# A change to a kernel

A Trainium2 kernel in raw Bass. Each change is traced through the code before it is run; then its result is given, and at the end why.

## The inputs

From the reference program:

~~~python
D_MODEL = 1024
BATCH = 1
SEQ = 256
DEPTH = 1
N_HEADS = 16
HEAD_DIM = 64
ATTN_WIDTH = N_HEADS * HEAD_DIM
KV_LATENT = 128
IDX_HEADS = 8
IDX_DIM = 64
TOPK_MAX = 256
Q_BLOCK = 128
RNN_WIDTH = 1024
RNN_BLOCKS = 16
RNN_BLOCK_DIM = RNN_WIDTH // RNN_BLOCKS
CONV_WIDTH = 4
LRU_C = 8.0
NORM_EPS = 1e-6
SPLITS = (ATTN_WIDTH, KV_LATENT, IDX_HEADS * IDX_DIM, IDX_DIM, IDX_HEADS, ATTN_WIDTH, RNN_WIDTH, RNN_WIDTH, 2 * D_MODEL)
IN_WIDTH = sum(SPLITS)
ROPE_THETA = 500000.0
MLA_HEADS = 8
MLA_NOPE = 64
MLA_ROPE = 32
MLA_V = 64
KV_LORA = 4 * MLA_V
Q_LORA = 3 * KV_LORA
ATTN_Q_BLOCK = 128
MOBA_HEADS = 8
MOBA_HD = 64
MOBA_ROT = MOBA_HD // 4
MOBA_BLOCK = 256
MOBA_TOPK = 3
MOBA_Q_CHUNK = 32
N_GROUPS = 4
EXPERTS_PER_GROUP = 8
N_EXPERTS = N_GROUPS * EXPERTS_PER_GROUP
EXPERT_TOPK = 2
EXPERT_FF = 256
EXPERT_BLOCK = 256
IN_WIDTH_2 = sum(IN_SPLITS)
_drawn_inputs = setup_inputs
def setup_inputs(seed=0):
    out = dict(first_inputs(seed))
    for name, value in second_inputs(seed + 1).items():
        if name != "x":
            out[name + "_2"] = value
    return out
def setup_inputs(seed=0):
    import zlib
    import numpy as np
    out = dict(_drawn_inputs(seed))
    spreads = {}
    factors = {'b_merge': 8.0,
     'kv_norm_gain': 8.0,
     'idx_ln_bias': 3.736,
     'conv_b': 2.815,
     'b_rg_a': 30.679,
     'b_rg_x': 8.0,
     'attn_norm_2': 7.525,
     'q_norm_2': 8.0,
     'kv_norm_2': 6.637,
     'b_router_group_2': 64.0,
     'final_norm_2': 21.599,
     'ffn_norm_2': 8.0,
     'b_router_expert_2': 21.76}
    for name, (base, spread) in spreads.items():
        noise = np.random.default_rng([zlib.crc32(name.encode()), seed]).standard_normal(out[name].shape)
        drawn = base * np.exp(spread * noise) if base else spread * noise
        out[name] = jnp.asarray(drawn.astype(out[name].dtype))
    for name, factor in factors.items():
        out[name] = (out[name] * factor).astype(out[name].dtype)
    return out
~~~

## The kernel

This version passes the check below. Parts that the changes do not touch are left out, as marked.

~~~python
import numpy as np
import concourse.bass as bass
from concourse import mybir
from contextlib import ExitStack
F32 = mybir.dt.float32
F32R = mybir.dt.float32r
I32 = mybir.dt.int32
U32 = mybir.dt.uint32
ACT = mybir.ActivationFunctionType
ALU = mybir.AluOpType
AX = mybir.AxisListType
P = 128
T = 256
NT = T // P
D = 1024
DC = D // P
# ... lines 17 to 20 left out
IDXH, IDXD = 8, 64
# ... lines 22 to 25 left out
ROPE, MROT = 32, 16
QL, KL = 768, 256
QC, KC = QL // P, KL // P
MLA_SCALE = float((HD2 + ROPE) ** -0.5)
MOBA_SCALE = float(HD2 ** -0.5)
NG, EPG = 4, 8
NE = NG * EPG
FF = 256
SLOTS = 2 * T
WIN = 64
CAUSAL = P + T
UNIT = 1024
RING = 6
# ... lines 39 to 45 stand in the diff
    ("cq", [2, 4, 6], "act"), ("ckv2", [2], "act"), ("qb", [2, 4], "act"), ("kb", [2, 4], "act"),
    ("vb", [4, 4], "act"), ("uq", [2, 4, 6, 8], "dve"), ("ukvk", [1, 1], "act"),
    ("ukvv", [1, 1], "act"), ("gates", [2, 4, 6, 8, 10, 12, 14, 16], "act"),
    ("omoba", [1, 2, 3, 4], "dve"), ("omla", [1, 2, 3, 4], "dve"), ("out2", [2, 4, 6, 8], "dve"),
]
FILL0, UNIT0, UNITS_AT, RELEASE = {}, {}, [], []
_u = 0
for _name, _ends, _eng in PLAN:
    FILL0[_name], UNIT0[_name] = len(UNITS_AT), _u
# ... lines 55 to 63 left out
NORMS = [(8, D), (1, LAT), (1, 1), (8, D), (8, D), (6, QL), (2, KL), (8, D), (8, D)]
N_X, N_CKV, N_KIDX, N_FIN1, N_ATT2, N_CQ, N_CKV2, N_FFN, N_OUT = range(9)
SQ0 = [sum((c + 1) // 2 for c, _ in NORMS[:k]) for k in range(10)]
NM0 = [sum(c for c, _ in NORMS[:k]) for k in range(10)]
VEC = {}
_c = 0
for _name, _n in [("norm_gain", 8), ("b_merge", 16), ("b_rg_a", 8), ("b_rg_x", 8), ("kv_norm_gain", 1),
                  ("idx_ln_gain", 1), ("idx_ln_bias", 1), ("conv_w", 32), ("conv_b", 8), ("lru_lambda", 8),
# ... lines 72 to 75 left out
NVEC = _c
CST = {}
_c = 0
for _name, _n in [("ident", P), ("mean64", P), ("swap", P), ("before", P), ("dist", CAUSAL),
# ... lines 80 to 84 left out
def build(nc, x_t, vecs, consts, w_widx, w_rg, w_uk, w_uv, w_kr, w_router, w_dense, w_expert, out):
    ctx = ExitStack()
    with ctx:
        def sb(name, shape, dt=F32):
            return ctx.enter_context(nc.sbuf_tensor(name, shape, dt))
        def sem(name):
            return ctx.enter_context(nc.semaphore(name))
# ... lines 92 to 98 left out
        hT = sb2("hT", [P, DC, T])
# ... lines 100 to 102 left out
        wkr = sb2("wkr", [P, DC, 2 * ROPE])
        big = sb2("big", [P, 18 * 1024 + 512])
        vec = sb("vec", [P, NVEC])
        cst = sb("cst", [P, NCST])
        xT = sb("xT", [P, DC, T])
        wrt = sb("wrt", [P, DC, NG + NE])
        wu = sb("wu", [P, 2 * UNIT])
        root = sb("root", [P, T])
        rinv = sb("rinv", [P, T])
# ... lines 112 to 116 left out
        th = sb("th", [P, 2, 2 * T])
# ... lines 118 to 128 left out
        K = 1024
# ... lines 130 to 133 left out
        PT = at(attn, 4 * CAUSAL, 2, CAUSAL)
        qT = at(big, 0, 8, T)
        oT = qT
        xr = at(big, 2 * K, 8, T + CONV)
        la = at(big, 2 * K, 8, T)
        u = at(big, 5 * K - 512, 8, T)
        ra = at(big, 7 * K - 512, 8, T)
        ib = at(big, 9 * K - 512, 8, T)
        sg = at(big, 11 * K - 512, 8, T)
# ... lines 143 to 148 stand in the diff
        zc = at(small, K, 2, T)
        kiT = at(small, K + 512, T)
        cT = at(small, K + 768, T)
        widx = at(small, 2 * K + 256, 2, IDXH)
        kk = at(small, K, 2, T)
        v1 = [at(small, 0, H1 * HD1), at(small, 2 * K + 512, H1 * HD1)]
        score = at(small, 3 * K + 512, CAUSAL)
        Dm = at(small, 4 * K, CAUSAL)
        top8 = at(small, 4 * K + 512, 2, 8)
        sq1 = at(small, 2 * K + 512, 2, T)
# ... lines 159 to 193 left out
        early = {6: wu[:], 7: attn[:, 0:2 * UNIT], 8: big[:, 16 * K + 512:18 * K + 512],
                 9: scr.rearrange("p c t -> p (c t)"), 10: hT.rearrange("p c t -> p (c t)"),
                 11: big[:, 9 * K:11 * K]}
        rt = at(small, K, 1024)
        def V(name, i=0, n=1):
            return vec[:, VEC[name] + i:VEC[name] + i + n]
        def C(name, n, i=0):
            return cst[:, CST[name] + i:CST[name] + i + n]
        ident, ones = C("ident", P), V("ones", 0, P)
        D0, D1, L0, L1, TB, QB, OB, UB = [ctx.enter_context(nc.psum_tensor(n, [P, 512], F32))
                                          for n in ("D0", "D1", "L0", "L1", "TB", "QB", "OB", "UB")]
        DB, LB = [D0, D1], [L0, L1]
        arrived = [sem(f"panel_arrived_{i}") for i in range(DRING)]
# ... lines 207 to 213 stand in the diff
        unit_done, panel_used = sem("unit_done"), sem("expert_panel_used")
        rel = {"act": sem("bank_released_by_act"), "dve": sem("bank_released_by_dve")}
        sq, ssq, rooted, rinvd, normed = [sem(n) for n in ("squared", "sumsq_ready", "rooted", "rinv_ready", "normed")]
        tanhd = sem("tanh_ready")
        vstep, astep = sem("vector_step"), sem("scalar_step")
        mean_ready, centered, kidx_ready, widx_mm, widx_ready = [sem(n) for n in (
            "mean_ready", "centered", "kidx_ready", "widx_matmul", "widx_ready")]
        idx_mm, idx_relu, idx_acc = sem("idx_scores"), sem("idx_relu"), sem("idx_accumulated")
# ... lines 222 to 239 left out
        hi_of["htok"], lo_of["htok"] = sem("htok_rounded"), sem("htok_rest_ready")
# ... lines 241 to 248 left out
        def r32(ap):
            return bass.AP(rounded[ap.tensor.name], ap.offset, ap.ap)
        def dense_unit(n):
            return ring[:, (n // 2) % DRING, (n % 2) * UNIT:(n % 2 + 1) * UNIT]
        def hi_unit(n):
            return ring[:, DRING + (n % HI_UNITS) // 2, (n % 2) * UNIT:(n % 2 + 1) * UNIT]
        def expert_slot(p):
            return (p + DRING - 2) % RING
        def freed(eng, f):
            eng.wait_ge(rel[RELEASE[f]], RELEASED[f])
        def kept(eng, stage, i):
            freed(eng, FILL0[stage] + i)
        def filled(eng, stage, i):
            f = FILL0[stage] + i
            if eng is rounding["engine"]:
                rounding["advance"](UNITS_AT[f] + HI_UNITS)
            eng.wait_ge(unit_done, UNITS_AT[f])
            return DB[f % 2]
# ... lines 267 to 286 left out
        def expert_banks(b):
            return (D0, D1)[b], (TB, L1)[b], (QB, L0)[b], (OB, UB)[b]
        def o_bank(m):
            return (UB, OB)[m % 2]
        rounding = {"engine": None, "advance": None}
        def x1_src(eng, stage):
            def src(c, w):
                kept(eng, stage, c // 2)
                return xT[:, c:c + w, :]
            return src
        def x3_src(eng):
            def src(c, w):
                eng.wait_ge(comb, c // 2 + 1)
                return xT[:, c:c + w, :]
            return src
        block = ctx.enter_context(nc.Block())
        @block.sync
# ... lines 304 to 313 stand in the diff
            for p in range(1, DRING):
                panel(p, w_dense[p])
            sp_.dma_start(wrg, w_rg.rearrange("p (a c t) -> p a c t", a=2, c=8)).then_inc(s_in["wrg"], 16)
            sp_.dma_start(wuk, w_uk.rearrange("p (c t) -> p c t", c=8)).then_inc(s_in["wuk"], 16)
            sp_.dma_start(wuv, w_uv.rearrange("p (c t) -> p c t", c=16)).then_inc(s_in["wuv"], 16)
            sp_.dma_start(wkr[:], w_kr.rearrange("p (c t) -> p c t", c=DC)).then_inc(s_in["wkr"], 16)
            sp_.dma_start(wrt[:], w_router.rearrange("p (c t) -> p c t", c=DC)).then_inc(s_in["wrt"], 16)
            laps = DENSE_PANELS // DRING
            with sp_.Fori(1, laps) as lap:
                for slot in range(DRING):
                    sp_.wait_ge(unit_done, lap * (2 * DRING) + (2 * slot + 2 - 2 * DRING))
                    sp_.dma_start(ring[:, slot, :], w_dense[bass.ds(lap * DRING + slot, 1)].rearrange(
                        "a p n -> p (a n)")).then_inc(arrived[slot], 16)
            for p in range(laps * DRING, DENSE_PANELS):
                sp_.wait_ge(unit_done, 2 * (p - DRING) + 2)
                panel(p % DRING, w_dense[p])
            def early_panel(p):
                sp_.dma_start(early[p], w_expert[p - 1]).then_inc(early_arrived[p], 16)
            def expert(p, it=None):
                row = p - (p > UNUSED_PANEL) - 2 * (p > 3 * NE)
                src = w_expert[row] if it is None else w_expert[bass.ds(it * RING + (p - 1), 1)].rearrange(
                    "a p n -> p (a n)")
                sp_.dma_start(ring[:, expert_slot(p), :], src).then_inc(earrived[expert_slot(p)], 16)
            sp_.wait_ge(o_mm, H1 + 2 * H2)
            for p in (6, 7, 8):
                early_panel(p)
            for p in range(RING):
                if p != UNUSED_PANEL:
# ... lines 342 to 346 left out
                    sp_.wait_ge(unit_done, 2 * last + 2)
                    expert(p)
            sp_.wait_ge(ssq, N_FFN + 1)
            early_panel(9)
            sp_.wait_ge(htok_mm, 4)
            early_panel(10)
            sp_.wait_ge(xs_mm, DC)
            early_panel(11)
            for p in range(2 * RING, 3 * RING):
                sp_.wait_ge(panel_used, p + 1 - 2 * RING)
                expert(p)
            with sp_.Fori(3, 3 * NE // RING) as lap:
                for p in range(RING):
                    sp_.wait_ge(panel_used, lap * RING + (p + 1 - RING))
                    expert(p, lap)
            sp_.wait_ge(panel_used, 3 * NE + 3 - RING)
            expert(3 * NE + 2)
            for c in range(0, DC, 2):
                sp_.wait_ge(normed, NM0[N_OUT] + c + 2)
                sp_.dma_start(out[:, c * T:(c + 2) * T].rearrange("p (c t) -> p c t", c=2),
                              hT[:, c:c + 2, :]).then_inc(stored, 16)
            sp_.wait_ge(stored, 16 * (DC // 2))
        @block.tensor
        def _(pe):
            mm = nc.tensor.matmul
            seen = [0]
            def unit(n):
                if n >= seen[0]:
                    pe.wait_ge(lo_ready, n + 1)
                    seen[0] = n + 1
                return hi_unit(n), dense_unit(n)
            def mm3(out_, w, x, ws, xs_, start, stop):
                for m, (i, j) in enumerate(((0, 0), (0, 1), (1, 0))):
                    last = mm(out_, r32(w[i][ws]), r32(x[j][xs_]), start=start and m == 0, stop=stop and m == 2)
                return last
            def open_bank(stage, i):
                f = FILL0[stage] + i
                if f >= 2:
                    freed(pe, f - 2)
                return DB[f % 2]
            def chunk(stage, c, src, kc=DC, split=None, per=2):
                bank = open_bank(stage, c // 2) if c % 2 == 0 else DB[(FILL0[stage] + c // 2) % 2]
                w = unit(UNIT0[stage] + c)
                dst = bank[:, (c % 2) * T:(c % 2 + 1) * T]
                if split is None:
                    for k in range(kc):
                        last = mm3(dst, w, src, np.s_[:, k * P:(k + 1) * P], np.s_[:, k, :], k == 0, k == kc - 1)
                else:
                    for k in range(kc):
                        if k % per == 0:
                            pe.wait_ge(hi_of[split], k // per + 1)
                        for i in range(2):
                            mm(dst, r32(w[i][:, k * P:(k + 1) * P]), r32(src[0][:, k, :]),
                               start=(k + i == 0), stop=False)
                    for k in range(kc):
                        if k % per == 0:
                            pe.wait_ge(lo_of[split], k // per + 1)
                        last = mm(dst, r32(w[0][:, k * P:(k + 1) * P]), r32(src[1][:, k, :]),
                                  start=False, stop=(k == kc - 1))
                last.then_inc(unit_done, 1)
            h2 = (scr, hT)
            def sumsq(n, lhs=None, src=scr):
                nch = NORMS[n][0]
                if n:
                    pe.wait_ge(rooted, n)
                for c in range(nch):
                    pe.wait_ge(sq, SQ0[n] + c // 2 + 1)
# ... lines 414 to 439 stand in the diff
                if j >= 2:
                    pe.wait_ge(idx_relu, j - 1)
                lo = IDXD * (j % 2)
                mm(LB[j % 2][:, 0:P], qi[lo:lo + IDXD, j // 2, 0:P], kiT[lo:lo + IDXD, 0:P], start=True, stop=True)
                mm(LB[j % 2][:, P:CAUSAL], qi[lo:lo + IDXD, j // 2, P:T], kiT[lo:lo + IDXD, 0:T],
                   start=True, stop=True).then_inc(idx_mm, 1)
            for c in range(1, 8):
                chunk("xrnn", c, h2)
            def rg_gates(c):
# ... lines 449 to 452 left out
                for g in range(2):
                    last = mm(LB[c % 2][:, g * T:(g + 1) * T], wrg[:, g, c, :], u[:, c, :], start=True, stop=True)
                last.then_inc(gate_mm, 1)
            def values(n):
                if n >= 2:
                    pe.wait_ge(v1_ready, n - 1)
                mm((OB, TB)[n % 2][:, :], cT[:, (n // 2) * P:(n // 2 + 1) * P],
                   wu[:, UNIT + (n % 2) * 512:UNIT + (n % 2 + 1) * 512], start=True, stop=True).then_inc(v1_mm, 1)
            pe.wait_ge(s_in["wrg"], 16)
            pe.wait_ge(s_in["wuv"], 16)
            pe.wait_ge(normed, NM0[N_CKV] + 1)
            for c in range(8):
                chunk("q", c, h2)
# ... lines 466 to 483 left out
            def pv(a, v_of):
# ... lines 485 to 487 left out
                dst = o_bank(a // 2)[HD1 * (a % 2):HD1 * (a % 2 + 1)]
# ... lines 489 to 495 left out
            pe.wait_ge(s_in["wuk"], 16)
# ... lines 497 to 499 left out
            for i in range(H1 + 1):
                m, lo = i // 2, HD1 * (i % 2)
                if i < H1 and i % 2 == 0:
                    if m:
                        pe.wait_ge(kk_ready, m)
                    mm(QB[:, 0:T], wuk[:, m, :], cT, start=True, stop=True).then_inc(kk_mm, 1)
# ... lines 506 to 516 left out
            pe.wait_ge(lo_of["u"], 4)
# ... lines 518 to 537 left out
            def swap(i):
                if i >= 2:
                    pe.wait_ge(rotated, i - 1)
                src = (qb if i < 2 else kb)[:, (i % 2) * 2:(i % 2) * 2 + 2, :]
                mm(LB[i % 2][:, :], C("swap", P), src, start=True, stop=True).then_inc(swap_mm, 1)
# ... lines 543 to 547 left out
            for i in range(2):
                bank = open_bank("vb", i)
            vb_banks = [DB[(FILL0["vb"] + i) % 2] for i in range(2)]
            for k in range(DC):
# ... lines 552 to 555 left out
                if k % 2:
                    last.then_inc(unit_done, 1)
            pe.wait_ge(lo_of["wkr"], 1)
# ... lines 559 to 565 left out
            pe.wait_ge(lo_of["ck"], 1)
            w = unit(UNIT0["ukvk"])
            for m in range(4):
                bank = open_bank("ukvk", m // 2) if m % 2 == 0 else DB[(FILL0["ukvk"] + m // 2) % 2]
# ... lines 570 to 572 left out
            last.then_inc(unit_done, 1)
            w = unit(UNIT0["ukvv"])
            for tt in range(NT):
                bank = open_bank("ukvv", tt)
# ... lines 577 to 579 left out
            last.then_inc(unit_done, 1)
# ... lines 581 to 605 left out
            def half_chunks(stage, src):
                for i in range(4):
                    bank, w = open_bank(stage, i), unit(UNIT0[stage] + i)
# ... lines 609 to 612 left out
                    last.then_inc(unit_done, 1)
            pe.wait_ge(lo_of["ob"], 4)
            half_chunks("omoba", (ob_hi, oB))
            pe.wait_ge(lo_of["oa"], 4)
# ... lines 617 to 620 left out
            pe.wait_ge(s_in["wrt"], 16)
            for k in range(DC):
                pe.wait_ge(normed, NM0[N_FFN] + k + 1)
                last = mm(QB[0:NG + NE, 0:T], wrt[:, k, :], hT[:, k, :], start=(k == 0), stop=(k == DC - 1))
            last.then_inc(rlog_mm, 1)
            def htok_transposes(n):
                if n >= 2:
                    pe.wait_ge(hi_of["htok"], n - 1)
# ... lines 629 to 642 left out
            mm(QB[:, 2 * NE:4 * NE], ones, A, start=True, stop=True).then_inc(cnt_mm, 1)
            for c in range(DC):
                if c >= 2:
                    pe.wait_ge(xs_ready, c - 1)
                for tt in range(NT):
                    if c == 0:
                        pe.wait_ge(selected, tt + 1)
                        pe.wait_ge(lo_of["htok"], 2 * tt + 2)
# ... lines 651 to 696 left out
            def gate_up_step(it, c):
                since(pe, xe_ready, it, c)
                since(pe, act_ready, it, c - 2)
                first = it is None and c < 2
# ... lines 701 to 740 left out
            def ysm_transposes(n):
                if n >= 2:
                    pe.wait_ge(lo_of["ysm"], n - 1)
# ... lines 744 to 747 left out
            def combine(c):
                if c % 2 == 0 and c >= 4:
                    pe.wait_ge(comb, c // 2 - 1)
                for s in range(SLOTS // P):
                    if c % 4 == 0:
                        pe.wait_ge(lo_of["ysm"], c + s + 1)
# ... lines 754 to 759 left out
            pe.wait_ge(lo_of["swt"], 1)
# ... lines 761 to 764 left out
            sumsq(N_OUT)
        @block.scalar
        def _(act):
            A_ = nc.scalar.activation
            taken = [0]
            def advance(n):
                while taken[0] < min(n, DENSE_UNITS):
                    j = taken[0]
                    if j % 2 == 0:
                        act.wait_ge(arrived[(j // 2) % DRING], 16 * (j // 2 // DRING + 1))
                    if j >= HI_UNITS:
                        act.wait_ge(unit_done, j - HI_UNITS + 1)
                    A_(r32(hi_unit(j)), dense_unit(j), ACT.Copy).then_inc(hi_ready, 1)
                    taken[0] += 1
            rounding["engine"], rounding["advance"] = act, advance
            def round_pieces(name, full, hi, wait, pieces=4, per=2):
                for i in range(pieces):
                    wait(i)
                    A_(r32(hi[:, per * i:per * i + per, :]), full[:, per * i:per * i + per, :],
                       ACT.Copy).then_inc(hi_of[name], 1)
            def squares(n, src, dst=scr):
                nch = NORMS[n][0]
                if n and dst is scr:
                    act.wait_ge(ssq, n)
                for c in range(0, nch, 2):
                    w = min(2, nch - c)
                    A_(dst[:, c:c + w, :], src(c, w), ACT.Square).then_inc(sq, 1)
            def rootmean(n):
                act.wait_ge(ssq, n + 1)
                if n:
                    act.wait_ge(rinvd, n)
                act.wait_ge(vstep, 1)
                A_(root[:], UB[:, 0:T], ACT.Sqrt, bias=sp[:, 9, 0:1], scale=1.0 / NORMS[n][1]).then_inc(rooted, 1)
# ... lines 798 to 827 stand in the diff
                   ACT.Copy).then_inc(rel["act"], 1)
            for j in range(IDXH):
                act.wait_ge(idx_mm, j + 1)
                if j >= 2:
                    act.wait_ge(idx_acc, j - 1)
                A_(S[:, j % 2, :], LB[j % 2][:, 0:CAUSAL], ACT.Relu).then_inc(idx_relu, 1)
            conv_in(0)
            for i in range(1, 4):
                conv_in(i)
            def q_in(i):
                bank = filled(act, "q", i)
                A_(qT[:, 2 * i:2 * i + 2, :], bank[:, :].rearrange("p (a b) -> p a b", a=2), ACT.Copy,
                   scale=float(HD1 ** -0.5)).then_inc(rel["act"], 1)
            def rg_tanh(c):
                act.wait_ge(gate_mm, c + 1)
                A_(ra[:, c, :], LB[c % 2][:, 0:T], ACT.Tanh, bias=halfb[:, 16 + c:17 + c], scale=0.5)
                A_(ib[:, c, :], LB[c % 2][:, T:2 * T], ACT.Tanh, bias=halfb[:, 24 + c:25 + c],
                   scale=0.5).then_inc(gates, 1)
            def v1_in(n):
                act.wait_ge(v1_mm, n + 1)
                A_(v1[n // 2][:, (n % 2) * 512:(n % 2 + 1) * 512], (OB, TB)[n % 2][:, :], ACT.Copy).then_inc(v1_ready, 1)
# ... lines 849 to 863 left out
            def decays(c0, c1):
                for c in range(c0, c1):
                    A_(la[:, c, :], ra[:, c, :], ACT.Exp, bias=sp[:, 8, c:c + 1], scale=sp[:, 8, c:c + 1]).then_inc(decay, 1)
                    act.wait_ge(decay, 2 * c + 1)
                    A_(ra[:, c, :], ra[:, c, :], ACT.Tanh, bias=sp[:, 7, c:c + 1], scale=sp[:, 7, c:c + 1]).then_inc(decay, 1)
# ... lines 869 to 880 left out
            def ptcopy(a):
# ... lines 882 to 884 left out
                A_(PT[:, a % 2, :], TB[:, 0:CAUSAL], ACT.Copy).then_inc(pt_ready, 1)
            def half_tanh(f, stage, i):
                bank = filled(act, stage, i)
                if f >= 2:
                    act.wait_ge(rel["dve"], f - 1)
                A_(th[:, f % 2, :], bank[:, :], ACT.Tanh, scale=0.5).then_inc(tanhd, 1)
            def merge_gate(i):
                bank = filled(act, "merge", i)
# ... lines 893 to 897 left out
                last.then_inc(rel["act"], 1)
            for i in range(H1 + 2):
                if i < H1 and i % 2 == 0:
# ... lines 901 to 904 left out
                    A_(kk[:, m % 2, :], QB[:, 0:T], ACT.Copy).then_inc(kk_ready, 1)
# ... lines 906 to 919 left out
            round_pieces("m1", tm, m_hi, lambda i: act.wait_ge(mixed, i + 1))
            advance(UNITS_AT[FILL0["out1"] + 3] + HI_UNITS)
            squares(N_FIN1, x1_src(act, "out1"))
            act.wait_ge(unit_done, UNITS_AT[FILL0["out1"] + 3])
# ... lines 924 to 929 left out
            act.wait_ge(rinvd, N_ATT2)
            A_(root[:], ss2, ACT.Sqrt, bias=sp[:, 9, 0:1], scale=1.0 / D).then_inc(rooted, 1)
            round_pieces("att2", hT, scr, lambda i: act.wait_ge(normed, NM0[N_FIN1] + 2 * i + 2))
            def keep(stage, i, dst, n=2):
                bank = filled(act, stage, i)
                A_(dst, bank[:, :].rearrange("p (a b) -> p a b", a=n), ACT.Copy).then_inc(rel["act"], 1)
            act.wait_ge(unit_done, UNITS_AT[FILL0["aproj"] + 3])
# ... lines 937 to 941 left out
            act.wait_ge(rel["act"], RELEASED[FILL0["ckv2"]])
# ... lines 943 to 948 left out
            round_pieces("cq", cqT, cq_hi, lambda i: act.wait_ge(normed, NM0[N_CQ] + 2 * i + 2), 3)
            round_pieces("ck", ckT, ck_hi, lambda i: act.wait_ge(normed, NM0[N_CKV2] + 2), 1)
            for i in range(2):
                bank = filled(act, "vb", i)
                A_(vb[:, i, :], bank[:, :], ACT.Copy).then_inc(rel["act"], 1)
            advance(UNITS_AT[FILL0["uq"] + 3] + HI_UNITS)
            for i in range(2):
                bank = filled(act, "ukvk", i)
                v = bank[:, :].rearrange("p (a b) -> p a b", a=2)
                A_(kh[0:64, 4 * i:4 * i + 4:2, :], v[0:64], ACT.Copy)
                A_(kh[0:64, 4 * i + 1:4 * i + 4:2, :], v[64:128], ACT.Copy).then_inc(rel["act"], 1)
            for i in range(2):
                bank = filled(act, "ukvv", i)
                A_(vh[:, i, :], bank[:, :], ACT.Copy).then_inc(rel["act"], 1)
            for i in range(2 * H2 + 1):
# ... lines 964 to 966 left out
                if i < 2 * H2:
                    exps(a)
                    if i % 2:
                        g = i // 2
                        bank = filled(act, "gates", g)
                        A_(tg2[:, 2 * g:2 * g + 2, :], bank[:, :].rearrange("p (a b) -> p a b", a=2), ACT.Tanh,
                           scale=0.5).then_inc(rel["act"], 1)
            advance(UNITS_AT[FILL0["omla"] + 3] + HI_UNITS)
            round_pieces("m2", tg2, m2_hi, lambda i: act.wait_ge(mixed, 4 + i + 1))
# ... lines 976 to 978 left out
            for n in range(4):
                act.wait_ge(htok_mm, n + 1)
                piece = np.s_[:, n // 2, (n % 2) * 512:(n % 2 + 1) * 512]
                A_(htok[piece], LB[n % 2][:, :], ACT.Copy).then_inc(htok_ready, 1)
                A_(r32(htok_hi[piece]), LB[n % 2][:, :], ACT.Copy).then_inc(hi_of["htok"], 1)
# ... lines 984 to 989 left out
            for c in range(DC):
                act.wait_ge(xs_mm, c + 1)
                A_(xs[:, c, 0:SLOTS], DB[c % 2][:, :], ACT.Copy).then_inc(xs_ready, 1)
            for s2 in range(2):
                act.wait_ge(swt_mm, s2 + 1)
                A_(SWT[:, 2 * s2:2 * s2 + 2, :], LB[s2][:, :].rearrange("p (a b) -> p a b", a=2),
                   ACT.Copy).then_inc(swt_ready, 1)
            act.wait_ge(offs, 1)
            def gate_tanh(c):
                b = c % 2
                A_(th[0:WIN, b, 0:FF], expert_banks(b)[0][0:WIN, 0:FF], ACT.Tanh, scale=0.5).then_inc(gate_t, 1)
            def act_t(c):
                b = c % 2
                A_(actT[:, b], expert_banks(b)[1][:, 0:2 * P].rearrange("p (a b) -> p a b", a=2)[:, :, 0:WIN],
                   ACT.Copy).then_inc(at_ready, 1)
            def down_keep(c):
                b = c % 2
                A_(ye[:, b, :], expert_banks(b)[2][:, :], ACT.Copy).then_inc(ye_ready, 1)
# ... lines 1008 to 1034 left out
            for n in range(8):
                act.wait_ge(ysm_mm, n + 1)
                A_(r32(ysm_hi[:, n % 4, (n // 4) * 512:(n // 4 + 1) * 512]), LB[n % 2][:, :],
                   ACT.Copy).then_inc(hi_of["ysm"], 1)
# ... lines 1039 to 1041 left out
        def _(pool):
            g = nc.gpsimd
            for n in range(DENSE_UNITS):
                pool.wait_ge(hi_ready, n + 1)
                w = dense_unit(n)
                g.tensor_tensor(r32(w), w, r32(hi_unit(n)).bitcast(F32), ALU.subtract).then_inc(lo_ready, 1)
            for n in range(4):
                pool.wait_ge(hi_of["htok"], n + 1)
                f, h = [a[:, n // 2, (n % 2) * 512:(n % 2 + 1) * 512] for a in (htok, htok_hi)]
                g.tensor_tensor(r32(f), f, r32(h).bitcast(F32), ALU.subtract).then_inc(lo_of["htok"], 1)
            pool.wait_ge(offs, 1)
            pool.wait_ge(padz, 3)
            def stage(c, off):
                g.tensor_copy(xe[:, c % 2], xs[:, :, bass.ds(off, WIN)]).then_inc(xe_ready, 1)
            def stage_step(it, c):
# ... lines 1057 to 1060 left out
                stage(c, off)
            crowded = pool.value_load(rt[0:1, 544:545].bitcast(I32), min_val=0, max_val=1)
            with pool.If(crowded):
                pool.wait_ge(xs_ready, DC)
                with pool.Fori(0, NE // 2) as it:
                    for c in range(2):
                        for j in range(WINDOWS):
                            n = c * WINDOWS + j
                            stage(c, window_offset(pool, it * (2 * WINDOWS) + n))
# ... lines 1070 to 1073 left out
                expert_steps(pool, stage_step)
        @block.vector
        def _(dve):
            v = nc.vector
            count = [0]
            def step(ins):
                count[0] += 1
                ins.then_inc(vstep, 1)
# ... lines 1082 to 1094 stand in the diff
                for i in range(first, first + pieces):
                    dve.wait_ge(hi_of[name], i + 1)
                    f = full[:, per * i:per * i + per, :]
                    v.tensor_tensor(r32(f), f, r32(hi[:, per * i:per * i + per, :]).bitcast(F32),
                                    ALU.subtract).then_inc(lo_of[name], 1)
            def split(name, full, hi, i, per=1):
# ... lines 1101 to 1113 stand in the diff
            v.tensor_scalar(sp[:, 0, :], V("lru_lambda", 0, 8), -1.0, None, ALU.mult).then_inc(sp_step, 1)
            dve.wait_ge(sp_step, 1)
            v.tensor_tensor(sp[:, 1, :], sp[:, 0, :], V("lru_lambda", 0, 8), ALU.max).then_inc(sp_step, 1)
            dve.wait_ge(sp_act, 1)
            v.tensor_scalar(sp[:, 3, :], sp[:, 2, :], 1.0, None, ALU.add).then_inc(sp_step, 1)
            dve.wait_ge(sp_step, 3)
            step(v.tensor_scalar(sp[:, 5, :], sp[:, 3, :], 1.0, None, ALU.is_equal))
            step(stt(sp[:, 6, :], sp[:, 3, :], -1.0, sp[:, 5, :], ALU.add, ALU.add))
            step(v.reciprocal(sp[:, 7, :], sp[:, 6, :]))
            dve.wait_ge(sp_act, 2)
            step(v.tensor_tensor(sp[:, 6, :], sp[:, 4, :], sp[:, 5, :], ALU.add))
            step(v.tensor_tensor(sp[:, 6, :], sp[:, 6, :], sp[:, 2, :], ALU.mult))
            step(v.tensor_tensor(sp[:, 6, :], sp[:, 6, :], sp[:, 7, :], ALU.mult))
# ... lines 1127 to 1134 stand in the diff
            dve.wait_ge(normed, NM0[N_KIDX] + 1)
            v.tensor_scalar(kiT, kiT, V("idx_ln_bias"), None, ALU.add).then_inc(kidx_ready, 1)
            dve.wait_ge(widx_ready, 1)
            dve.wait_ge(s_in["cst"], 16)
            tiles = [(0, P), (P, T)]
            for j in range(IDXH):
                dve.wait_ge(idx_relu, j + 1)
                if j:
                    dve.wait_ge(idx_acc, j)
                for tt, (c0, n) in enumerate(tiles):
                    acc = score[:, c0:c0 + n]
                    last = stt(acc, S[:, j % 2, c0:c0 + n], widx[:, tt, j:j + 1],
                               acc if j else C("causal", n, c0), ALU.mult, ALU.add)
                last.then_inc(idx_acc, 1)
# ... lines 1149 to 1154 left out
            step(v.tensor_scalar(score, score, TAKEN / 2, -BIG, ALU.is_gt, ALU.mult))
            v.tensor_tensor(Dm, score, C("dist", CAUSAL), ALU.add).then_inc(mask_ready, 1)
            dve.wait_ge(padded, 1)
            for c in range(8):
                kept(dve, "xrnn", c // 2)
                step(v.tensor_scalar(u[:, c, :], xr[:, c, 4:4 + T], V("conv_w", 3 * 8 + c), V("conv_b", c),
                                     ALU.mult, ALU.add))
                for t in (2, 1, 0):
                    ins = stt(u[:, c, :], xr[:, c, 1 + t:1 + t + T], V("conv_w", t * 8 + c), u[:, c, :],
                              ALU.mult, ALU.add)
# ... lines 1165 to 1190 left out
            def silu2(f, stage, i, dst):
                bank = DB[(FILL0[stage] + i) % 2]
                dve.wait_ge(tanhd, f + 1)
                stt(dst[:, 2 * i:2 * i + 2, :], th[:, f % 2, :].rearrange("p (a b) -> p a b", a=2), 1.0,
                    bank[:, :].rearrange("p (a b) -> p a b", a=2), ALU.add, ALU.mult).then_inc(rel["dve"], 1)
            dve.wait_ge(mask_ready, 1)
            def lru(i):
                if i == 0:
                    dve.wait_ge(sq_a, 4)
                    stt(lru_m, lru_m, 1.0, ra, ALU.add, ALU.mult).then_inc(m_ready, 1)
# ... lines 1201 to 1209 left out
                elif 8 <= i < 12:
                    c = 2 * (i - 8)
                    kept(dve, "grnn", i - 8)
                    stt(u[:, c:c + 2, :], u[:, c:c + 2, :], 0.5, sr[:, c:c + 2, :]).then_inc(h_ready, 1)
                    dve.wait_ge(h_ready, i - 7)
                    split("u", u, u_hi, i - 8, 2)
            for i in range(H1 + 2):
# ... lines 1217 to 1221 left out
                if i >= 3 and i % 2:
# ... lines 1223 to 1225 left out
                    stt(oT[:, m, :], o_bank(m)[:, 0:T], 0.5, sg[:, m, :]).then_inc(o_ready, 1)
# ... lines 1227 to 1233 left out
            def layer_end(proj_r, proj_a, gate_r, gate_a, out_stage, cut, hi):
                for stage, gate in ((proj_r, gate_r), (proj_a, gate_a)):
                    for i in range(4):
                        bank = filled(dve, stage, i)
                        g = gate[:, 2 * i:2 * i + 2, :]
                        stt(g, g, 1.0, bank[:, :].rearrange("p (a b) -> p a b", a=2), ALU.add,
                            ALU.mult).then_inc(rel["dve"], 1)
                        if gate is gate_a:
                            kept(dve, stage, i)
                            v.tensor_tensor(g, g, gate_r[:, 2 * i:2 * i + 2, :], ALU.add).then_inc(mixed, 1)
                    if gate is gate_a:
                        rest_of(cut, gate_a, hi)
                for i in range(4):
                    bank = filled(dve, out_stage, i)
                    r = xT[:, 2 * i:2 * i + 2, :]
                    stt(r, bank[:, :].rearrange("p (a b) -> p a b", a=2), 0.5, r, ALU.mult,
                        ALU.add).then_inc(rel["dve"], 1)
# ... lines 1251 to 1254 left out
            dve.wait_ge(normed, NM0[N_FIN1])
            v.reciprocal(rinv[:], root[:]).then_inc(rinvd, 1)
            dve.wait_ge(rinvd, N_FIN1 + 1)
            dve.wait_ge(ssq, N_ATT2 + 1)
            step(v.tensor_tensor(ss2, QB[:, 0:T], rinv[:], ALU.mult))
            v.tensor_tensor(ss2, ss2, rinv[:], ALU.mult).then_inc(ms2_ready, 1)
            dve.wait_ge(ms2_ready, 1)
            dve.wait_ge(rooted, N_ATT2 + 1)
            v.reciprocal(ss2, root[:]).then_inc(rinvd, 1)
            dve.wait_ge(rinvd, N_ATT2 + 1)
            step(v.tensor_tensor(ss2, ss2, rinv[:], ALU.mult))
            for c in range(DC):
                stt(hT[:, c, :], xT[:, c, :], both_gains[:, c:c + 1], ss2).then_inc(normed, 1)
            rest_of("att2", hT, scr)
            for c in range(DC):
                stt(xT[:, c, :], xT[:, c, :], V("final_norm_gain", c), rinv[:]).then_inc(normed, 1)
            dve.wait_ge(s_in["wkr"], 16)
# ... lines 1272 to 1279 left out
            def rotate(i):
# ... lines 1281 to 1285 left out
                v.tensor_tensor(x2, x2, r, ALU.add).then_inc(rotated, 1)
# ... lines 1287 to 1292 left out
            v.tensor_tensor(kh[64:96, :, :], rot[64:96, 0:1, 0:T].to_broadcast([32, H2, T]),
                            rot[64:96, 1:2, 0:T].to_broadcast([32, H2, T]), ALU.add).then_inc(kr_ready, 1)
# ... lines 1295 to 1298 left out
            for i in range(4):
                bank = filled(dve, "uq", i)
# ... lines 1301 to 1303 left out
                h2 = slice(2 * i, 2 * i + 2)
# ... lines 1305 to 1310 left out
                v.tensor_tensor(qh[64:96, h2, :], r[:, 0], r[:, 1], ALU.add).then_inc(rel["dve"], 1)
            for i in range(2 * H2 + 1):
# ... lines 1313 to 1316 left out
                if i >= 2 and i % 2 == 0:
                    m = (i - 2) // 2
                    dve.wait_ge(o_mm, H1 + 2 * m + 2)
                    dst = oB if m < 4 else oA
                    v.tensor_copy(dst[:, m % 4, :], o_bank(m)[:, 0:T]).then_inc(o_ready, 1)
# ... lines 1322 to 1346 left out
            v.tensor_scalar(rlogT[0:NG + NE, :], QB[0:NG + NE, 0:T], V("b_router")[0:NG + NE], None,
                            ALU.add).then_inc(rlog_kept, 1)
# ... lines 1349 to 1373 left out
            v.tensor_tensor(pair(320, NE), OH[:, :, 0, :], OH[:, :, 1, :], ALU.add).then_inc(onehot, 1)
            v.tensor_scalar(negm, gtop[:, :, 0], -1.0, None, ALU.mult).then_inc(gate_neg, 1)
            v.tensor_tensor(diff, etop[:, :, 1], etop[:, :, 0], ALU.subtract).then_inc(topd, 1)
# ... lines 1377 to 1385 left out
            for tt in range(NT):
                step(v.tensor_scalar(r32(sel[:, tt, :]), iota, pos[:, tt, 0:1], None, ALU.is_equal))
                stt(r32(sel[:, tt, :]), iota, pos[:, tt, 1:2], r32(sel[:, tt, :]).bitcast(F32),
                    ALU.is_equal, ALU.add).then_inc(selected, 1)
# ... lines 1390 to 1485 left out
def constants():
# ... lines 1487 to 1500 left out
    def tables(rot):
        half = rot // 2
        inv = np.power(f(500000.0), -np.arange(half, dtype=f) / f(half)).astype(f)
# ... lines 1504 to 1514 left out
def pack(g):
    w = g["w_in"][0]
    cut = np.cumsum([0, 1024, 128, 512, 64, 8, 1024, 1024, 1024, 2048])
    q, ckv, qi, ki, wi, ga, xr, gr, mg = [w[:, a:b] for a, b in zip(cut[:-1], cut[1:])]
    w2 = g["w_in_2"][0]
    cut = np.cumsum([0, QL, KL, ROPE, 512, 512, 512, D, D])
    cq, ck, kr, qb, kb, vb, gA, gB = [w2[:, a:b] for a, b in zip(cut[:-1], cut[1:])]
# ... lines 1522 to 1550 left out
    vecs = np.concatenate([cols[n] if n in cols else by_chunk(g[n][0]) for n in VEC], 1)
# ... lines 1552 to 1558 left out
    wkr = k_major(np.concatenate([kr, kr[:, half:], kr[:, :half]], 1)).reshape(P, -1)
# ... lines 1560 to 1578 left out
~~~

## The check

Each version is built for the chip and then run in the instruction-level simulator with its race detector on. The run must end, and the outputs must be finite and agree with the reference within bounds. A version can fail by a data race, a semaphore race, a deadlock, NaN or inf, wrong values, a read of memory that it has not written, or a refusal by the build. The simulator fills memory that was never written with NaN and refuses most reads of bytes that still belong to an earlier tile.

## Change 1, to the kernel above

~~~diff
--- before.py
+++ after.py
@@ -39,7 +39,7 @@
 DRING = 4
 HI_UNITS = 2 * (RING - DRING)
 PLAN = [
-    ("ckv_kidx", [2], "act"), ("qidx", [2, 4], "act"), ("xrnn", [2, 4, 6, 8], "act"),
+    ("ckv_kidx", [2], "dve"), ("qidx", [2, 4], "dve"), ("xrnn", [2, 4, 6, 8], "act"),
     ("q", [2, 4, 6, 8], "act"), ("gattn", [2, 4, 6, 8], "dve"), ("grnn", [2, 4, 6, 8], "dve"),
     ("merge", [2, 4, 6, 8, 10, 12, 14, 16], "act"), ("rproj", [2, 4, 6, 8], "dve"),
     ("aproj", [2, 4, 6, 8], "dve"), ("out1", [2, 4, 6, 8], "dve"),
@@ -143,6 +143,7 @@
         sr = at(big, 13 * K - 512, 8, T)
         lru_m = at(big, 16 * K + 512, 8, T)
         u_hi, o_hi, m_hi = la, ra, ib
+        x0_hi, x0_lo = sg, sr
         tm = at(big, 15 * K - 512, 16, T)
         wrg = at(big, 15 * K - 512, 2, 8, P)
         qi = at(small, 0, 4, T)
@@ -207,7 +208,7 @@
         earrived = [sem(f"expert_panel_arrived_{i}") for i in range(RING)]
         early_arrived = {p: sem(f"early_panel_arrived_{p}") for p in early}
         hi_ready, lo_ready = sem("unit_rounded"), sem("unit_rest_ready")
-        SPLITS = ("x", "widx", "u", "o", "m1", "att2", "wkr", "cq", "ck", "ob", "oa", "m2", "ysm", "swt")
+        SPLITS = ("x0", "x", "widx", "u", "o", "m1", "att2", "wkr", "cq", "ck", "ob", "oa", "m2", "ysm", "swt")
         hi_of = {n: sem(f"{n}_rounded") for n in SPLITS}
         lo_of = {n: sem(f"{n}_rest_ready") for n in SPLITS}
         s_in = {n: sem(f"in_{n}") for n in ("x0", "x1", "vec", "cst", "widx", "wrg", "wuk", "wuv", "wkr", "wrt")}
@@ -304,10 +305,10 @@
         def _(sp_):
             def panel(slot, src):
                 return sp_.dma_start(ring[:, slot, :], src).then_inc(arrived[slot], 16)
+            sp_.dma_start(vec[:], vecs).then_inc(s_in["vec"], 16)
             for h in range(2):
                 sp_.dma_start(xT[:, 4 * h:4 * h + 4, :], x_t[:, 4 * h * T:4 * (h + 1) * T].rearrange(
                     "p (c t) -> p c t", c=4)).then_inc(s_in[f"x{h}"], 16)
-            sp_.dma_start(vec[:], vecs).then_inc(s_in["vec"], 16)
             panel(0, w_dense[0])
             sp_.dma_start(widx_w[:], w_widx.rearrange("p (c t) -> p c t", c=DC)).then_inc(s_in["widx"], 16)
             sp_.dma_start(cst[:, 0:NCST], consts).then_inc(s_in["cst"], 16)
@@ -414,26 +415,40 @@
                     last = mm(UB[:, 0:T], ones if lhs is None else lhs, src[:, c, :],
                               start=(c == 0), stop=(c == nch - 1))
                 last.then_inc(ssq, 1)
-            pe.wait_ge(s_in["vec"], 16)
+            def first_chunk(dst):
+                w = hi_unit(0), dense_unit(0)
+                for k in range(DC):
+                    pe.wait_ge(hi_of["x0"], k + 1)
+                    if k == 0:
+                        pe.wait_ge(hi_ready, 1)
+                    mm(dst, r32(w[0][:, k * P:(k + 1) * P]), r32(x0_hi[:, k, :]), start=(k == 0), stop=False)
+                for k in range(DC):
+                    pe.wait_ge(lo_of["x0"], k + 1)
+                    mm(dst, r32(w[0][:, k * P:(k + 1) * P]), r32(x0_lo[:, k, :]), start=False, stop=False)
+                pe.wait_ge(lo_ready, 1)
+                for k in range(DC):
+                    last = mm(dst, r32(w[1][:, k * P:(k + 1) * P]), r32(x0_hi[:, k, :]), start=False, stop=(k == DC - 1))
+                last.then_inc(unit_done, 1)
+            x0 = (x0_hi, x0_lo)
+            first_chunk(open_bank("ckv_kidx", 0)[:, 0:T])
             sumsq(N_X)
-            for c in range(2):
-                chunk("ckv_kidx", c, h2, split="x" if c == 0 else None)
-            chunk("qidx", 0, h2)
+            chunk("ckv_kidx", 1, x0)
+            chunk("qidx", 0, x0)
             pe.wait_ge(s_in["cst"], 16)
             kept(pe, "ckv_kidx", 0)
             mm(OB[:, 0:T], C("mean64", P), zc[:, 1, :], start=True, stop=True).then_inc(mean_ready, 1)
-            chunk("qidx", 1, h2)
+            chunk("qidx", 1, x0)
             sumsq(N_CKV, src=sq1)
+            chunk("qidx", 2, x0)
+            sumsq(N_KIDX, C("mean64", P), src=sq1[:, 1:2, :])
+            chunk("qidx", 3, x0)
+            chunk("xrnn", 0, h2, split="x")
             pe.wait_ge(lo_of["widx"], 1)
             for tt in range(NT):
                 for k in range(DC):
                     last = mm3(QB[:, tt * IDXH:(tt + 1) * IDXH], h2, (widx_hi, widx_w),
                                np.s_[:, k, tt * P:(tt + 1) * P], np.s_[:, k, :], k == 0, k == DC - 1)
             last.then_inc(widx_mm, 1)
-            chunk("qidx", 2, h2)
-            sumsq(N_KIDX, C("mean64", P), src=sq1[:, 1:2, :])
-            chunk("qidx", 3, h2)
-            chunk("xrnn", 0, h2)
             pe.wait_ge(kidx_ready, 1)
             kept(pe, "qidx", 1)
             for j in range(IDXH):
@@ -798,30 +813,33 @@
             def x_in(c, w):
                 act.wait_ge(s_in["x0" if c < 4 else "x1"], 16)
                 return xT[:, c:c + w, :]
+            act.wait_ge(s_in["vec"], 16)
+            for c in range(DC):
+                if c % 4 == 0:
+                    act.wait_ge(s_in["x0" if c < 4 else "x1"], 16)
+                A_(r32(x0_hi[:, c, :]), xT[:, c, :], ACT.Copy, scale=V("norm_gain", c)).then_inc(hi_of["x0"], 1)
+            advance(1)
             squares(N_X, x_in)
+            advance(2)
             rootmean(N_X)
-            advance(2)
+            advance(HI_UNITS)
             round_pieces("x", hT, scr, lambda i: act.wait_ge(normed, 2 * i + 2))
-            advance(HI_UNITS)
             act.wait_ge(sp_step, 2)
             A_(sp[:, 2, :], sp[:, 1, :], ACT.Exp, scale=-1.0).then_inc(sp_act, 1)
             act.wait_ge(sp_step, 3)
             A_(sp[:, 4, :], sp[:, 3, :], ACT.Ln).then_inc(sp_act, 1)
-            bank = filled(act, "ckv_kidx", 0)
-            A_(zc, bank[:, :].rearrange("p (a b) -> p a b", a=2), ACT.Copy).then_inc(rel["act"], 1)
-            act.wait_ge(rel["act"], 1)
+            kept(act, "ckv_kidx", 0)
             squares(N_CKV, lambda c, w: zc[:, 0:1, :], sq1)
+            advance(HI_UNITS + 2)
             rootmean(N_CKV)
+            advance(HI_UNITS + 4)
             act.wait_ge(centered, 1)
             squares(N_KIDX, lambda c, w: zc[:, 1:2, :], sq1[:, 1:2, :])
+            rootmean(N_KIDX)
+            advance(HI_UNITS + 6)
             act.wait_ge(widx_mm, 1)
             A_(widx, QB[:, 0:2 * IDXH].rearrange("p (a b) -> p a b", a=2), ACT.Copy,
                scale=float(IDXH ** -0.5)).then_inc(widx_ready, 1)
-            rootmean(N_KIDX)
-            for i in range(2):
-                bank = filled(act, "qidx", i)
-                A_(qi[:, 2 * i:2 * i + 2, :], bank[:, :].rearrange("p (a b) -> p a b", a=2), ACT.Copy,
-                   scale=float(IDXD ** -0.5)).then_inc(rel["act"], 1)
             def conv_in(i):
                 bank = filled(act, "xrnn", i)
                 A_(xr[:, 2 * i:2 * i + 2, CONV:CONV + T], bank[:, :].rearrange("p (a b) -> p a b", a=2),
@@ -1082,13 +1100,15 @@
                 dve.wait_ge(vstep, count[0])
             def stt(out_, in0, scalar, in1, op0=ALU.mult, op1=ALU.mult):
                 return v.scalar_tensor_tensor(out=out_, in0=in0, scalar=scalar, in1=in1, op0=op0, op1=op1)
-            def norm(n, src, dst, gain):
+            def norm(n, src, dst, gain, first=None):
                 nch = NORMS[n][0]
                 dve.wait_ge(rooted, n + 1)
                 if n:
                     dve.wait_ge(normed, NM0[n])
                 v.reciprocal(rinv[:], root[:]).then_inc(rinvd, 1)
                 dve.wait_ge(rinvd, n + 1)
+                if first:
+                    first()
                 for c in range(nch):
                     stt(dst(c), src(c), V(gain, c), rinv[:]).then_inc(normed, 1)
             def rest_of(name, full, hi, pieces=4, per=2, first=0):
@@ -1101,13 +1121,23 @@
                 v.tensor_copy(r32(hi[:, per * i:per * i + per, :]), full[:, per * i:per * i + per, :]).then_inc(hi_of[name], 1)
                 rest_of(name, full, hi, 1, per, i)
             step(v.memset(sp[:, 9, :], EPS))
-            dve.wait_ge(s_in["vec"], 16)
-            dve.wait_ge(s_in["x0"], 16)
-            dve.wait_ge(s_in["x1"], 16)
-            norm(N_X, lambda c: xT[:, c, :], lambda c: hT[:, c, :], "norm_gain")
+            for c in range(DC):
+                dve.wait_ge(hi_of["x0"], c + 1)
+                stt(r32(x0_lo[:, c, :]), xT[:, c, :], V("norm_gain", c), r32(x0_hi[:, c, :]).bitcast(F32),
+                    ALU.mult, ALU.subtract).then_inc(lo_of["x0"], 1)
+            rinv2 = rinv[:].unsqueeze(1).to_broadcast([P, 2, T])
+            def scaled(stage, i, dst, scale):
+                bank = filled(dve, stage, i)
+                stt(dst, bank[:, :].rearrange("p (a b) -> p a b", a=2), scale, rinv2).then_inc(rel["dve"], 1)
+            norm(N_X, lambda c: xT[:, c, :], lambda c: hT[:, c, :], "norm_gain",
+                 lambda: scaled("ckv_kidx", 0, zc, 1.0))
+            scaled("qidx", 0, qi[:, 0:2, :], float(IDXD ** -0.5))
+            dve.wait_ge(mean_ready, 1)
+            v.tensor_tensor(zc[:, 1, :], zc[:, 1, :], OB[:, 0:T], ALU.subtract).then_inc(centered, 1)
             rest_of("x", hT, scr)
             dve.wait_ge(s_in["widx"], 16)
             split("widx", widx_w, widx_hi, 0, DC)
+            scaled("qidx", 1, qi[:, 2:4, :], float(IDXD ** -0.5))
             v.memset(xr[:, :, 0:CONV], 0.0).then_inc(padded, 1)
             step(v.tensor_tensor(both_gains[:], V("final_norm_gain", 0, 8), V("attn_norm_2", 0, 8), ALU.mult))
             step(v.tensor_scalar(halfb[:], V("b_merge", 0, 32), 0.5, None, ALU.mult))
@@ -1127,8 +1157,7 @@
             step(stt(sp[:, 6, :], sp[:, 0, :], 0.0, sp[:, 6, :], ALU.max, ALU.add))
             step(v.tensor_scalar(sp[:, 7, :], sp[:, 6, :], LRU_C / 2, None, ALU.mult))
             v.tensor_scalar(sp[:, 8, :], sp[:, 6, :], -LRU_C / 2, None, ALU.mult).then_inc(sp_ready, 1)
-            dve.wait_ge(mean_ready, 1)
-            v.tensor_tensor(zc[:, 1, :], zc[:, 1, :], OB[:, 0:T], ALU.subtract).then_inc(centered, 1)
+            dve.wait_ge(rel["dve"], 1)
             norm(N_CKV, lambda c: zc[:, 0, :], lambda c: cT, "kv_norm_gain")
             dve.wait_ge(centered, 1)
             norm(N_KIDX, lambda c: zc[:, 1, :], lambda c: kiT, "idx_ln_gain")
~~~

### Trace

1. Hunks in order.
- PLAN: the fills `ckv_kidx` and `qidx` are now released by "dve" instead of "act". This touches `RELEASE`, `RELEASED`, `rel["dve"]` and `rel["act"]`.
- Aliases: `x0_hi, x0_lo = sg, sr`, both in `big`.
- SPLITS gains "x0", hence the semaphores `hi_of["x0"]` and `lo_of["x0"]`.
- sync: the `vec` DMA moves ahead of the two `xT` DMAs.
- PE: `first_chunk` is new. Units 1 to 5 take `x0` instead of `h2`, `qidx` 2 and 3 move, and `xrnn` 0 with `split="x"` and the widx matmuls come after them.
- ACT: eight scaled copies into `x0_hi`; the `advance` calls are re-spaced; the copies out of D0 and D1 for `ckv_kidx` and `qidx` are gone; `rootmean(N_KIDX)` precedes the widx copy.
- DVE: `norm` gains `first`; the `x0_lo` loop and `scaled` are new; the `centered` subtract moves up; `scaled("qidx", 1, ...)` stands after the widx split; a `rel["dve"]` wait precedes `norm(N_CKV)`.

2. Space of `x0_hi` and `x0_lo`. With K = 1024, `sg` spans 11K-512 to 13K-512 and `sr` spans 13K-512 to 15K-512 (8*256 = 2048 words each). `wrg` starts at 15K-512 and is loaded early, but does not reach below that. `xr` spans 2K to about 4K+32. No printed early writer meets them before unit 5 is done, and `big` comes from `sb2` like the other tensors used through `r32`. No overlap appears.

3. Can the start of PE run? ACT waits for `vec` and each half of `xT`, writes `x0_hi` chunk by chunk, then `advance(1)` gives `hi_ready` 1. DVE waits `hi_of["x0"]` at 1..8 and gives `lo_of["x0"]` 1..8. Pool waits `hi_ready` 1, rewrites dense unit 0 in place and gives `lo_ready` 1. `first_chunk` uses only `hi_unit(0)` until `pe.wait_ge(lo_ready, 1)`, so the in-place rewrite is not read early. `unit_done` becomes 1.

4. In `sumsq(N_X)` PE waits `sq` 1..4. ACT produces these after `advance(1)`, then `advance(2)` lets unit 1 through, and `rootmean(N_X)` needs `ssq` 1 and `vstep` 1, the latter from the memset of `sp[:, 9, :]`. `rooted` is 1. PE runs `chunk("ckv_kidx", 1, x0)` on `lo_ready` 2, so `unit_done` is 2. D0's first half is complete before the second half's start flag clears the bank's bits, so its data stands.

5. DVE in `norm(N_X)`: reciprocal, `rinvd` 1, then `first()`, which waits `unit_done` 2, reads D0 as the only PSUM tensor, multiplies by broadcast `rinv` from SBUF, and gives `rel["dve"]` 1. Legal operands. The eight `normed` follow. On ACT `advance(HI_UNITS)` takes units 2 and 3 with no `unit_done` wait, since j < 4. PE runs `qidx` 0 into D1, `unit_done` 3; `kept(pe, "ckv_kidx", 0)` passes on `rel["dve"]` 1; the mean matmul gives `mean_ready`; `qidx` 1 gives `unit_done` 4. DVE `scaled("qidx", 0, ...)` passes at 4, and `centered` follows.

6. Does PE then get past `sumsq(N_CKV, src=sq1)`? It waits `rooted` 1, which holds, and `sq` at SQ0[1] + 0 + 1. SQ0[1] = (8+1)//2 = 4, so the wait is for 5. `squares(N_X)` has given 4. The fifth must come from ACT's `squares(N_CKV, ...)`.

7. Where is ACT? After `advance(HI_UNITS)` it does `round_pieces("x", ...)` on `normed` 2, 4, 6, 8, which all come in step 5. The next line is `act.wait_ge(sp_step, 2)`, then the Exp, then `act.wait_ge(sp_step, 3)`, the Ln, `kept(act, "ckv_kidx", 0)`, and only then `squares(N_CKV, ...)`. So the fifth `sq` needs `sp_step` 2 and 3.

8. Who increments `sp_step`? The printed increments are on DVE: the `sp[:, 0, :]` multiply, the `sp[:, 1, :]` max and the `sp[:, 3, :]` add. In the new order DVE does `rest_of("x", hT, scr)` (fed by `hi_of["x"]` 1..4 from step 7), waits `s_in["widx"]`, does `split("widx", ...)`, then `scaled("qidx", 1, qi[:, 2:4, :], ...)`, then the `xr` memset, `both_gains`, `halfb`, and only then the first `sp_step` line. These stand in one contiguous printed stretch.

9. What does `scaled("qidx", 1, ...)` wait for? `filled(dve, "qidx", 1)` waits `unit_done` at `UNITS_AT`. The loop filling that list is left out, but `ckv_kidx` holds 2 units and qidx's ends are [2, 4]; the fill holds units 4 and 5, so the count is 2 + 4 = 6. ACT's `rounding` branch is not taken by DVE. `unit_done` 5 and 6 come from `chunk("qidx", 2, x0)` and `chunk("qidx", 3, x0)`, both of which stand after `sumsq(N_CKV, src=sq1)` in PE's program.

10. Cycle. PE waits for `sq` 5 with `unit_done` at 4. ACT, which would give `sq` 5, waits for `sp_step` 2 with it at 0. DVE, which would give `sp_step`, waits for `unit_done` 6. Could an engine overtake? Semaphore waits sit in each engine's own instruction stream, in order; the PSUM page of the Trainium skill calls the ScalarE and VectorE queues strict FIFO, and TensorE's only reorder is a weight load, never past an unmet wait for `sq`. Nothing in Pool or sync produces any of the three. Moreover units 4 and 5 also need ACT's `advance(HI_UNITS + 2)`, which stands after `squares(N_CKV, ...)`, a second edge of the same loop.

11. Did the old code have it? There ACT copied `qidx` out itself, after its `sp_step` waits, and DVE had no wait on `qidx` before `sp_step`. The moved copy brought the wait onto DVE ahead of the softplus chain.

12. Remaining places. `half_tanh` waits `rel["dve"]` at f - 1 for reuse of `th[:, f % 2, :]`. Three new fills (one `ckv_kidx`, two `qidx`) now raise `rel["dve"]` by 3 before `gattn`. If the callers' f, left out, still counts from 0, that wait would be met early and `th` could be overwritten before `silu2` reads it. That place lies after the stall of step 10.

13. Is there a race before the stall? `zc` is rewritten by DVE only after `mean_ready`, hence after PE's read. `scr` is overwritten by `round_pieces` only after `normed`, which follows `rooted` and so PE's sumsq reads. D1 is read at `unit_done` 4, with no PE write to it pending. None appears.

14. Weighing. The `th` reuse is a later, possible race. The three-engine cycle of step 10 does not depend on the schedule: every run would stop with `unit_done` 4, `sq` 4 and `sp_step` 0. The forecast is a deadlock.

Verdict before the run: it deadlocks (chance of passing: 3 in 100).

### Result

The version deadlocked.

~~~text
DeadlockException: Deadlock detected!
simulate(): machine quiescent with 35 timeline(s) still parked — deadlock:
  core 0 I-371: parked on SemWait { wait: SyncWait { sync_type: semaphore, id: 162, ant_name: Some("squared"), wait_mode: sem_ge_imm, wait_value: Some(5), wait_reg: None }, receive_overhead_ns: 29 }
  core 0 I-5832: parked on SemWait { wait: SyncWait { sync_type: semaphore, id: 188, ant_name: Some("softplus_step"), wait_mode: sem_ge_imm, wait_value: Some(2), wait_reg: None }, receive_overhead_ns: 8 }
  core 0 I-6941: parked on SemWait { wait: SyncWait { sync_type: semaphore, id: 116, ant_name: Some("unit_rounded"), wait_mode: sem_ge_imm, wait_value: Some(5), wait_reg: None }, receive_overhead_ns: 35 }
[cut]
~~~

## Trying a fix

Step 10 found it: "squared" 5 is PE's sumsq(N_CKV), "softplus_step" 2 is ACT, and "unit_rounded" 5 is Pool awaiting unit 4; the cut hides DVE. scaled("qidx", 1) must follow the softplus chain yet precede norm(N_CKV), which overwrites rinv. Step 12's shifted count is mended too.

~~~diff
--- before.py
+++ after.py
@@ -905,5 +905,5 @@
                 bank = filled(act, stage, i)
                 if f >= 2:
-                    act.wait_ge(rel["dve"], f - 1)
+                    kept(act, "gattn", f - 2)
                 A_(th[:, f % 2, :], bank[:, :], ACT.Tanh, scale=0.5).then_inc(tanhd, 1)
             def merge_gate(i):
@@ -1138,5 +1138,4 @@
             dve.wait_ge(s_in["widx"], 16)
             split("widx", widx_w, widx_hi, 0, DC)
-            scaled("qidx", 1, qi[:, 2:4, :], float(IDXD ** -0.5))
             v.memset(xr[:, :, 0:CONV], 0.0).then_inc(padded, 1)
             step(v.tensor_tensor(both_gains[:], V("final_norm_gain", 0, 8), V("attn_norm_2", 0, 8), ALU.mult))
@@ -1158,5 +1157,6 @@
             step(v.tensor_scalar(sp[:, 7, :], sp[:, 6, :], LRU_C / 2, None, ALU.mult))
             v.tensor_scalar(sp[:, 8, :], sp[:, 6, :], -LRU_C / 2, None, ALU.mult).then_inc(sp_ready, 1)
-            dve.wait_ge(rel["dve"], 1)
+            scaled("qidx", 1, qi[:, 2:4, :], float(IDXD ** -0.5))
+            kept(dve, "qidx", 1)
             norm(N_CKV, lambda c: zc[:, 0, :], lambda c: cT, "kv_norm_gain")
             dve.wait_ge(centered, 1)
~~~

DVE now reaches `sp_step` 3 without `unit_done` 6, so ACT gives `sq` 5 and rounds units 4 and 5. PE's `sumsq(N_KIDX)` needs `rooted` 2 and `sq` 6, neither from `norm(N_CKV)`, so `unit_done` 6 comes and `rinv` is still the first norm's. The `kept` waits rest on `RELEASED`, likely a count per engine. Remaining risks are raw `rel` counts or early users of `sg` and `sr` in left-out lines. Chance of passing: 82 in 100.

The patched version passed the check.

The run confirms that the loop is gone, and no wait on the release counts stalled or raced in it; the patched version was not run on a chip. It cures the fault. `norm(N_CKV)` still stands behind `qidx` 1 on DVE, as it already did in change 1, since `scaled("qidx", 1, ...)` reads the `rinv` that this norm overwrites. "must follow the softplus chain" is too strong: following the third `sp_step` increment suffices. The `kept` waits rest on a guess at `RELEASED`. The `half_tanh` hunk is not proven, and likely adds only order that `open_bank` already gives.

## Why change 1 failed

The rule comes from the code: each engine meets its semaphore waits in program order, so waits that close a loop across engines never resolve. Before the change ACT copied `qidx` out after its own `sp_step` waits, and DVE ran the softplus chain with no wait for a `qidx` fill.

A chip would hang too: the hang page of the Trainium skill names unsatisfiable semaphore waits as a cause.

The trace in hindsight. The forecast was right. Step 10 decided it, joining the waits of steps 6, 7 and 9. Step 9 took its count from the plan, since the loop that fills `UNITS_AT` is left out. Step 12 overstates its danger. It missed an order that the printed helpers give: `open_bank` waits in `freed(pe, f - 2)` for the release that `silu2` raises after it reads `th`, and `half_tanh` waits in `filled` for the fill behind that. So if these fills go through `open_bank` in the plan's order, a wait met early does not by itself let `th` be overwritten. The failing run stopped before that place, and the patched version changed the wait, so neither run settles step 12's doubt.

To carry over. When a PSUM evacuation moves to another engine, list the increments that now stand behind its wait on that engine, and follow each to the engines that must run before the awaited matmul; repeat this for the repaired order, since moving one side can close a second loop or let an operand such as `rinv` be overwritten first.
